# A change to a kernel

A Trainium2 kernel in raw Bass. Each change is traced through the code before it is run; then its result is given, and at the end why.

## The inputs

From the reference program:

~~~python
D_MODEL = 1024
BATCH = 1
SEQ = 1024
DEPTH = 2
DEC_BATCH = 8
DEC_SEQ = 1
PAST_LEN = 1024
PAGE_SIZE = 128
N_A = DEPTH // 2
N_B = DEPTH - N_A
M_HEADS = 4
M_DK = 128
M_DV = 256
M_CHUNK = 64
M_IN = 2 * M_HEADS * M_DK + 2 * M_HEADS * M_DV + 2 * M_HEADS
D_FF = 2816
CONV_W = 3
MLA_HEADS = 16
Q_LORA = 384
KV_LORA = 256
QK_NOPE = 64
QK_ROPE = 32
V_HEAD = 64
ROPE_THETA = 10000.0
Q_BLOCK = 128
ATT_SCALE = (QK_NOPE + QK_ROPE) ** -0.5
EPS = 1e-6
kernel_name = 'yoco_mlstm_mla_convffn_adaln_step'
~~~

The reference program's inputs, by name, type and shape:

~~~text
x_prompt: float32 [1, 1024, 1024]
x_sample: float32 [8, 1, 1024]
state_mlstm_C: float32 [1, 8, 4, 128, 256]
state_mlstm_n: float32 [1, 8, 4, 128]
state_mlstm_m: float32 [1, 8, 4]
state_conv: float32 [2, 8, 2, 2816]
cache_ckv: float32 [80, 128, 256]
cache_kpe: float32 [80, 128, 32]
page_table: int32 [8, 8]
c_prompt: float32 [1, 1024]
c_sample: float32 [8, 1024]
g_norm1: float32 [2, 1024]
g_norm2: float32 [2, 1024]
w_ada: float32 [2, 1024, 6144]
b_ada: float32 [2, 6144]
w_up: float32 [2, 1024, 5632]
w_conv: float32 [2, 3, 2816]
b_conv: float32 [2, 2816]
w_down: float32 [2, 2816, 1024]
w_m_in: float32 [1, 1024, 3080]
b_m_gates: float32 [1, 8]
g_m_head: float32 [1, 4, 256]
w_m_out: float32 [1, 1024, 1024]
g_kv_in: float32 [1024]
w_ada_kv: float32 [1024, 2048]
b_ada_kv: float32 [2048]
w_dkv: float32 [1024, 288]
g_kv: float32 [256]
w_uk: float32 [256, 16, 64]
w_uv: float32 [256, 16, 64]
w_dq: float32 [1, 1024, 384]
g_q: float32 [1, 384]
w_uq: float32 [1, 384, 1536]
w_o: float32 [1, 1024, 1024]
g_final: float32 [1024]
~~~

## The kernel

This version passes the check below. Parts that the changes do not touch are left out, as marked.

~~~python
from contextlib import ExitStack, contextmanager
import concourse.bass as bass
from concourse import mybir
F32 = mybir.dt.float32
F32R = mybir.dt.float32r
I32 = mybir.dt.int32
ALU = mybir.AluOpType
ACT = mybir.ActivationFunctionType
AX = mybir.AxisListType
P = 128
D = 1024
KT = D // P
SEQ = 1024
NS = 8
NT = SEQ + NS
CH = NT // 3
NC9 = NS + 1
HEADS = 4
DV = 256
NCK = SEQ // P
NF = 2816 // P
EPS = 1e-6
MH = 16
KVL = 256
QL = 384
ATT_SCALE = float(64 + 32) ** -0.5
BIG = 1e30
SH1, SC1, GT1, SH2, SC2, GT2 = 0, 8, 16, 24, 32, 40
MODL = 48
SHKV, SCKV = 96, 104
NMOD = 112
G_HEAD, GPH = 4, 3
G_FF = G_HEAD + GPH * HEADS
U_GATES = 0
U_HEAD, UPH = 1, 8
U_FF0 = U_HEAD + HEADS * UPH
FF_UNITS = 3 * NF
U_DKV = U_FF0 + FF_UNITS
U_DQ = U_DKV + 3
U_PAIR = U_DQ + 3
UPP = 6
U_FF1 = U_PAIR + 4 * UPP
NU = U_FF1 + FF_UNITS
T_N0 = 0
T_GATES = 1
T_COLS = 2
T_HEAD, TPH = 3, 22
T_N1 = T_HEAD + HEADS * TPH
T_FF0 = T_N1 + 1
TPF = 12
FF_FILLS = 4 + 10 * TPF + 8
T_N2 = T_FF0 + FF_FILLS
T_DKV = T_N2 + 1
T_DQ = T_DKV + 3
T_CKN = T_DQ + 3
T_QN = T_CKN + 1
T_PAIR, TPP, TP1 = T_QN + 1, 50, 21
TK, TV, TQ, TR = range(4)
T_SAMP = T_PAIR + 4 * TPP
TPS = 4
T_N3 = T_SAMP + NS * TPS
T_FF1 = T_N3 + 1
T_N4 = T_FF1 + FF_FILLS
N_SQ, N_HN = KT, KT + 1
PER = {"dve_m": 32, "act_n": 8, "dve_n": 74, "dve_z": 28}
class Steps:
    def __init__(self, eng, sem):
        self.eng, self.sem, self.base, self.k, self.i, self.per = eng, sem, 0, 0, None, 0
    def done(self, ins):
        ins.then_inc(self.sem, 1)
        self.k += 1
    def sync(self):
        at = self.base + self.k
        self.eng.wait_ge(self.sem, at if self.i is None else self.i * self.per + at)
    def link(self, ins):
        self.done(ins)
        self.sync()
    @contextmanager
    def loop(self, start, end, per):
        self.base += self.k - start * per
        self.k, self.per = 0, per
        with self.eng.Fori(start, end) as i:
            self.i = i
            yield i
            assert self.k == per, (self.k, per)
        self.base += end * per
        self.k, self.i = 0, None
def build(nc, t):
    with ExitStack() as ctx:
        program(nc, t, ctx)
def program(nc, t, ctx):
    def sb(name, shape, dt=F32, scope=ctx):
        return scope.enter_context(nc.sbuf_tensor(name, shape, dt))
    def sem(name):
        return ctx.enter_context(nc.semaphore(name))
    ps = ctx.enter_context(nc.psum_tensor("ps", [P, 8, 512], F32))
    psf = ps[:, :, :].rearrange("p b c -> p (b c)")
    def slot(T):
        s = 3 * (T % 2)
        return ps[:, s:s + 3, 0:CH]
    def flat(T, n, off=0):
        o = 1536 * (T % 2) + off
        return psf[:, o:o + n]
    START, LIMIT = 16512, 229344
    class Region:
        def __init__(self, at):
            self.at = at
        def __call__(self, name, shape, dt=F32):
            n = 4
            for d in shape[1:]:
                n *= d
            n = (n + 31) // 32 * 32
            out = nc.alloc_sbuf_tensor_at(name, shape, dt, offset=self.at)
            self.at += n
            assert self.at <= LIMIT, (name, self.at, LIMIT)
            return out
    R = Region(START)
    x = R("x", [P, KT, NT])
    raw = [R(f"w_raw{j}", [P, KT, P]) for j in range(2)]
    hi = [R(f"w_hi{j}", [P, KT, P], F32R) for j in range(2)]
    lo = [R(f"w_lo{j}", [P, KT, P], F32R) for j in range(2)]
    araw = [R(f"ada_raw{j}", [P, KT, P]) for j in range(2)]
    mod = R("mod", [P, NMOD, NC9])
# ... lines 124 to 133 left out
    BASE = R.at
    R = Region(BASE)
# ... lines 136 to 141 left out
    R.at = o_pair
# ... lines 143 to 165 left out
    Q = Region(o_pair)
    g_, li, lf, m_ = (Q(n, [HEADS, NT]) for n in ("gate_g", "gate_li", "gate_lf", "gate_m"))
    Q = Region(o_hs)
    t3 = Q("gate_cols", [96, SEQ])
    rows = Q("gate_rows", [HEADS, 3, NT])
    Q = Region(o_bc + 4128)
    b_ = Q("gate_b", [HEADS, NT])
    Q = Region(o_bc + 8256)
    reset = Q("gate_reset", [HEADS, SEQ])
    nb = lambda t_, k, n=SEQ: t_[:, k * n:(k + 1) * n]
    M = dict(hnh=hnh_m, hnl=hnl_m, qT=nbuf_m[:, 0:NT], kT=nbuf_m[:, NT:2 * NT],
             vT=nbuf_m[:, 2 * NT:4 * NT].rearrange("p (j n) -> p j n", j=2),
# ... lines 178 to 188 left out
    R = Region(LIMIT - 2 * 4 * KT * P)
    hi.append(R("w_hi2", [P, KT, P], F32R))
    lo.append(R("w_lo2", [P, KT, P], F32R))
    TOP = LIMIT - 2 * 4 * KT * P
    ada_rows.append(Region(TOP - 4096)("ada_rows_f", [NC9, 2, 512]))
    def ffn_buffers(n):
        R = Region(BASE)
# ... lines 196 to 213 left out
    R = Region(BASE)
    B1 = dict(F0, sq=R("norm_squares_f0", [P, 2, SEQ]), acc=R("norm_sum_f0", [P, NT]))
    R = Region(BASE)
    L = {}
# ... lines 218 to 235 left out
    BL = dict(hnh=hn_L[0], hnl=hn_L[1], acc=acc_l, rstd=rstd_l,
# ... lines 237 to 239 left out
    R = Region(o_L)
    sq_l = R("norm_squares_l", [P, 2, SEQ])
    B2 = dict(BL, sq=sq_l, acc=R("norm_sum_l", [P, NT]))
    R = Region(o_L)
    L["cqh"], L["cql"] = R("cq_head", [P, 3, NT], F32R), R("cq_rest", [P, 3, NT], F32R)
    N = dict(qsn=qsn, qsp=qsp, act_per=PER["act_n"], dve_per=PER["dve_n"])
    o_mask = R.at
# ... lines 247 to 256 left out
    R = Region(o_att)
    Z = {}
    Z["wuk"], Z["wuv"] = R("w_uk_turned", [64, MH, KVL]), R("w_uv_plain", [P, 2, SEQ])
    E = Region(BASE)
# ... lines 261 to 267 left out
    Q = Region(o_L)
# ... lines 269 to 301 left out
    dve_step = sem("dve_step")
    full = sem("full")
    sq_ready = sem("sq_ready")
    sq_used = sem("sq_used")
# ... lines 306 to 340 left out
    lat_head = sem("lat_head")
    lat_split = sem("lat_split")
    latent_out = sem("latent_out")
    q_ready = sem("q_ready")
# ... lines 345 to 363 left out
    a_loaded = [sem("a_loaded0"), sem("a_loaded1")]
    free = [sem("free0"), sem("free1")]
    pt_full = [sem("pt_full0"), sem("pt_full1")]
    pt_copied = [sem("pt_copied0"), sem("pt_copied1")]
    kv_loaded = [sem(f"kv_loaded{j}") for j in range(4)]
    A = Steps(nc.scalar, act_step)
    def fl(eng, T, i=0, tper=0):
        eng.wait_ge(full, T + 1 + i * tper)
    def ev(eng, T, i=0, tper=0):
        eng.wait_ge(free[T % 2], T // 2 + 1 + i * (tper // 2))
    def take(T, i=0, tper=0):
        if not (isinstance(i, int) and T // 2 + i * (tper // 2) == 0):
            nc.tensor.wait_ge(free[T % 2], T // 2 + i * (tper // 2))
    def load_unit(u, i=0, per=0, n=KT):
        if not (isinstance(i, int) and u + i * per < 2):
            nc.sync.wait_ge(w_split, u - 1 + i * per)
        at = u + i * per
        nc.sync.dma_start(raw[u % 2][:, 0:n, :], t["w_units"][bass.ds(at, 1), :, 0:n, :]
                          .rearrange("a p k c -> p (a k) c")).then_inc(w_loaded[u % 2], 16)
    def split_unit(u, i, per, free_fill, tper, n=KT):
        pool, s = nc.gpsimd, ring(u + per)
        pool.wait_ge(w_loaded[u % 2], (u // 2 + 1) * 16 + i * (per // 2 * 16))
        if free_fill is not None:
            fl(pool, free_fill, i, tper)
        pool.tensor_tensor(hi[s][:, 0:n, :], raw[u % 2][:, 0:n, :],
                           ones[:, :].unsqueeze(1).to_broadcast([P, n, P]), ALU.mult).then_inc(w_head, 1)
        pool.wait_ge(w_head, u + 1 + i * per)
        pool.tensor_tensor(lo[s][:, 0:n, :], raw[u % 2][:, 0:n, :], hi[s][:, 0:n, :].bitcast(F32),
                           ALU.subtract).then_inc(w_split, 1)
    def ring(u):
        return (u % 2) if u < U_FF0 else (u - U_FF0) % 3
    def load_ada(u, i=0, per=0):
        if not (isinstance(i, int) and u + i * per < 2):
            nc.sync.wait_ge(a_used, u - 1 + i * per)
        at = u + i * per
        nc.sync.dma_start(araw[u % 2][:, :, :], t["ada_units"][bass.ds(at, 1)]
                          .rearrange("a p k c -> p (a k) c")).then_inc(a_loaded[u % 2], 16)
    def pe_ada_units(g, parts, bank, i=0, per=0, before=None):
        pe = nc.tensor
        if 0 in parts and before is not None:
            pe.wait_ge(a_free, before + i * per)
        for a in parts:
            pe.wait_ge(a_loaded[a % 2], (2 * g + a // 2 + 1) * 16 + i * (per * 32))
            for k in range(2):
                mm = pe.matmul(ps[0:NC9, bank, :], sc[:, 2 * a + k, :],
                               araw[a % 2][:, 4 * k:4 * k + 4, :].rearrange("p q c -> p (q c)"),
                               start=(a + k == 0), stop=(a + k == 4 and a == 3))
            mm.then_inc(a_used, 1)
    def dve_ada_rows(g, bank, i=0, per=0):
        nc.vector.wait_ge(a_used, 4 * g + 4 + i * (per * 4))
        nc.vector.tensor_copy(ada_rows[g >= G_FF - 1][:, bank - 6, :], ps[0:NC9, bank, :]).then_inc(a_rows, 1)
    def pe_ada_turn(g, bank, i=0, per=0):
        pe = nc.tensor
        pe.wait_ge(a_rows, g + 1 + i * per)
        for k in range(4):
            mm = pe.matmul(ps[:, bank, k * NC9:(k + 1) * NC9], ada_rows[g >= G_FF - 1][:, bank - 6, k * P:(k + 1) * P],
                           ident[0:NC9, 0:NC9], start=True, stop=True)
        mm.then_inc(a_turned, 1)
    def dve_ada(g, bank, i=0, per=0):
        dve = nc.vector
        dve.wait_ge(a_turned, g + 1 + i * per)
        at = 4 * g + i * (4 * per)
        dve.tensor_tensor(mod[:, bass.ds(at, 4), :],
                          ps[:, bank, 0:4 * NC9].rearrange("p (n c) -> p n c", c=NC9),
                          b_ada[:, bass.ds(at, 4)].unsqueeze(2).to_broadcast([P, 4, NC9]),
                          ALU.add).then_inc(a_free, 1)
    def products(out, wh, wl, xh, xl, cols, first, last):
        for p_, (w, v) in enumerate(((wh, xh), (wh, xl), (wl, xh))):
            for c, (a, b) in enumerate(cols):
                mm = nc.tensor.matmul(out(c), w, v[:, a:b], start=(first and p_ == 0),
                                      stop=(last and p_ == 2))
        return mm
    THIRDS = [(c * CH, (c + 1) * CH) for c in range(3)]
    def pe_up(u, i, per, T, tper, xh, xl, wait_k=None):
        pe, s = nc.tensor, ring(u + per)
        pe.wait_ge(w_split, u + 1 + i * per)
        take(T, i, tper)
        for kt in range(KT):
            if wait_k is not None:
                pe.wait_ge(hn_ready, wait_k + kt)
            mm = products(lambda c: slot(T)[:, c, :], hi[s][:, kt, :], lo[s][:, kt, :],
                          xh[:, kt, :], xl[:, kt, :], THIRDS, kt == 0, kt == KT - 1)
        mm.then_inc(full, 1)
    def pe_down(us, i, per, T, tper, tiles):
        nc.tensor.wait_ge(w_split, us[-1] + 1 + i * per)
        for m in range(KT):
            take(T + m, i, tper)
            for j, (u, (xh, xl)) in enumerate(zip(us, tiles)):
                mm = products(lambda c: slot(T + m)[:, c, :], hi[ring(u + per)][:, m, :],
                              lo[ring(u + per)][:, m, :], xh, xl, THIRDS, j == 0, j == len(us) - 1)
            mm.then_inc(full, 1)
    def dve_add_down(T, i, tper, gate, tmp):
        dve = nc.vector
        for m in range(KT):
# ... lines 458 to 466 left out
            dve.tensor_tensor(tmp[:, m, :], v[:, 2, SEQ - 2 * CH:CH], mod[:, gate + m, 1:NC9],
                              ALU.mult).then_inc(free[(T + m) % 2], 1)
        ev(dve, T + KT - 1, i, tper)
        dve.tensor_tensor(x[:, :, SEQ:NT], x[:, :, SEQ:NT], tmp[:, :, :], ALU.add)\
           .then_inc(x_done, 1)
    def act_squares(n, x_final, B):
        act = nc.scalar
        for k in range(KT):
            x_final(k)
            used = 6 * n + (0 if k < 2 else max(1, k - 2))
            if used:
                act.wait_ge(sq_used, used)
            act.activation(B["sq"][:, k % 2, :], x[:, k, 0:SEQ], ACT.Square).then_inc(sq_ready, 1)
        x_final(KT)
        act.activation(nsm[:, :, :], x[:, :, SEQ:NT], ACT.Square).then_inc(sq_ready, 1)
    def x_in(k):
        nc.scalar.wait_ge(x_loaded, 16 * KT)
    def x_added(xd):
        return lambda k: nc.scalar.wait_ge(x_done, xd + k + 1)
    def pool_sum_squares(n, B):
        pool, acc, sq = nc.gpsimd, B["acc"], B["sq"]
        for k in range(1, KT - 1):
            pool.wait_ge(sq_ready, 9 * n + k + 1)
            if k > 1:
                pool.wait_ge(sq_used, 6 * n + k - 1)
            pool.tensor_tensor(acc[:, 0:SEQ], sq[:, 0, :] if k == 1 else acc[:, 0:SEQ], sq[:, k % 2, :],
                               ALU.add).then_inc(sq_used, 1)
    def dve_sum_samples(n, B):
        nc.vector.wait_ge(sq_ready, 9 * n + 9)
        nc.vector.tensor_reduce(B["acc"][:, SEQ:NT], nsm[:, :, :].rearrange("p k s -> p s k"),
                                AX.X, ALU.add).then_inc(ss_ready, 1)
    SUMS = [(0, 512), (512, SEQ), (SEQ, NT)]
    def pe_total(n, r, T, B):
        pe = nc.tensor
        pe.wait_ge(sq_used, 6 * n + 6)
        take(T)
        for a, b in SUMS[:2]:
            pe.matmul(flat(T, b - a, a), ones[:, :], B["acc"][:, a:b], start=True, stop=False)
        pe.wait_ge(sq_ready, 9 * n + 8)
        for a, b in SUMS[:2]:
            pe.matmul(flat(T, b - a, a), ones[:, :], B["sq"][:, 1, a:b], start=False, stop=True)
        pe.wait_ge(ss_ready, r + 1)
        pe.matmul(flat(T, NS, SEQ), ones[:, :], B["acc"][:, SEQ:NT], start=True, stop=True)\
          .then_inc(full, 1)
    def act_std(T, width, dst):
        act = nc.scalar
        fl(act, T)
        act.activation(dst, flat(T, NT), ACT.Sqrt, scale=1.0 / width, bias=eps[:, 0:1])\
           .then_inc(free[T % 2], 1)
    def dve_norm_out(n, T, gain, scale_tile, shift_tile, B, S, used=None, keep=False):
        dve = nc.vector
# ... lines 518 to 559 left out
    def ff_units():
        fills = [0, 1, 2, 3] + [4, 5, 13, 13, 14, 15]
        return fills
    def sp_ffn(U, ada, l, F):
        def adas(u, i=0):
            if ada is not None:
                for k in range(4):
                    load_ada(u + k, i, 4)
# ... lines 568 to 581 left out
        for k in range(2):
            load_unit(U + 64 + k)
    def pool_ffn(U, T, last):
        fills = ff_units()
        for k in range(4):
            split_unit(U + k, 0, 0, last if k < 3 else T, 0)
        with nc.gpsimd.Fori(1, 11) as i:
            for k in range(6):
                split_unit(U + 4 + k - 6, i, 6, T + fills[4 + k - 3] - 12, 12)
        for k in range(2):
            split_unit(U + 64 + k, 0, 0, T + 9 * 12 + fills[4 + k + 3], 0)
# ... lines 593 to 605 left out
        def down(i, per, tper, U2, T2):
            pe.wait_ge(h_ready, base + 2 * i)
            pe_down([U2, U2 + 1], i, per, T2, tper, [(hh[:, f, :], hl[:, f, :]) for f in range(2)])
# ... lines 609 to 619 left out
    def conv_tile(S_dve, F, f, i, T, tper, hbase):
        dve = nc.vector
        ae, cv, si, ht, hh, hl = F["aext"], F["cv"], F["sil"], F["htmp"], F["hh"], F["hl"]
        w = lambda j: F["cwl"][:, f, j:j + 1]
        a = ae[:, f, :]
        ev(dve, T, i, tper)
# ... lines 626 to 641 left out
        dve.tensor_tensor(ht[:, f, :].rearrange("p (c n) -> p c n", n=CH),
                          si[:, :].rearrange("p (c n) -> p c n", n=CH), slot(T + 1),
                          ALU.mult).then_inc(free[(T + 1) % 2], 1)
    def rest_of_h(F, f, i, hbase):
        nc.vector.wait_ge(hh_ready, hbase + 2 * i + f + 1)
        nc.vector.tensor_tensor(F["hl"][:, f, :], F["htmp"][:, f, :], F["hh"][:, f, :].bitcast(F32),
                                ALU.subtract).then_inc(h_ready, 1)
# ... lines 649 to 680 left out
    def act_ffn(n, layer, T, F):
        act = nc.scalar
        hbase = 22 * layer
        def tile(f, i, T2, tper, first):
# ... lines 685 to 691 left out
            act.activation(F["aext"][:, f, 2:].rearrange("p (c n) -> p c n", n=CH), slot(T2), ACT.Copy)\
               .then_inc(free[T2 % 2], 1)
            act.wait_ge(cv_ready, hbase + 2 * i + f + 1)
            act.activation(F["sil"][:, :], F["cv"][:, :], ACT.Silu).then_inc(sil_ready, 1)
# ... lines 696 to 705 left out
        sp = nc.sync
# ... lines 707 to 713 left out
        def head_loads(h):
            rs = t["row_scratch"][bass.ds(h, 1)]
            sp.dma_start(bc[:, :, :], rs[:, 0:2, :].to_broadcast([P, 2, NT])).then_inc(head_loaded, 16)
            sp.dma_start(bs[:, :], rs[:, 2, SEQ:NT].to_broadcast([P, NS])).then_inc(head_loaded, 16)
            sp.dma_start(M["cs"][:, :, :], t["state_C"][bass.ds(h, 1)].rearrange("h b d v -> d (h b) v"))\
              .then_inc(head_loaded, 16)
            sp.dma_start(M["ns"][:, :], t["state_n"][bass.ds(h, 1)].rearrange("h d b -> d (h b)"))\
              .then_inc(head_loaded, 16)
        def head_outs(h):
            sp.dma_start(t["C_prompt"][bass.ds(h, 1)].rearrange("h d v -> d (h v)"), M["caug"][:, 0:DV])\
              .then_inc(head_out, 16)
            sp.dma_start(t["n_prompt"][bass.ds(h, 1)].rearrange("h d v -> d (h v)"), M["caug"][:, DV:DV + 1])\
              .then_inc(head_out, 16)
            sp.dma_start(t["C_sample"][bass.ds(h, 1)].rearrange("h b d v -> d (h b) v"), M["cs"][:, :, :])\
              .then_inc(head_out, 16)
            sp.dma_start(t["n_sample"][bass.ds(h, 1)].rearrange("h d b -> d (h b)"), M["ns"][:, :])\
              .then_inc(head_out, 16)
        def units(h, ks):
            for k in ks:
                load_unit(U_HEAD + k, h, UPH)
        def ada(h, ks):
            for k in ks:
                load_ada(4 * G_HEAD + k, h, 4 * GPH)
        def rest_of_head(h):
            units(h, range(2, 4))
            ada(h, range(2))
            units(h, range(4, 6))
            ada(h, range(2, 4 * GPH))
            units(h, range(6, 8))
# ... lines 743 to 755 left out
    def pool_mlstm():
        split_unit(0, 0, 0, None, 0)
        fills = [0, 1, 2, 3, 10, 11, 21, 21]
        with nc.gpsimd.Fori(0, HEADS) as h:
            for k in range(UPH):
                if k == 0:
                    f = T_HEAD - 1
                elif k == 1:
                    f = T_HEAD - 1
                else:
                    f = T_HEAD + fills[k - 2]
                split_unit(U_HEAD + k, h, UPH, f, TPH)
    def gate_rows(S, M):
# ... lines 769 to 772 left out
        v = slot(T_GATES)
        c3 = lambda a: a.rearrange("p (c n) -> p c n", n=CH)
        S.done(dve.tensor_scalar(c3(li[:, :]), v[0:HEADS], M["bg"][:, 0:1], None, ALU.add))
        dve.tensor_copy(c3(g[:, :]), v[64:64 + HEADS]).then_inc(free[T_GATES % 2], 1)
        ev(dve, T_GATES)
        S.link(dve.tensor_scalar(g[:, :], g[:, :], M["bg"][:, 1:2], None, ALU.add))
# ... lines 779 to 790 left out
        S.done(dve.memset(M["mp"][:, 0:1], 0.0))
        ck = lambda a: a.rearrange("p (c n) -> p c n", n=P)
        S.done(dve.tensor_copy(M["mp"][:, 1:NCK], ck(m[:, 0:SEQ])[:, 0:NCK - 1, P - 1]))
        S.link(dve.tensor_copy(rows[:, 1, SEQ:NT], rows[:, 0, SEQ:NT]))
# ... lines 795 to 803 left out
        dve.tensor_copy(M["cols"][:, :, :, :].rearrange("p h q c -> p c q h"),
                        flat(T_COLS, SEQ).rearrange("p (c q z) -> p c q z", c=NCK, z=32)[:, :, 0:3, 0:HEADS])\
           .then_inc(free[T_COLS % 2], 1)
    def act_rows(M):
        act = nc.scalar
# ... lines 809 to 820 left out
    def pe_mlstm(M):
# ... lines 822 to 824 left out
        pe.wait_ge(rows_ready, 1)
        take(T_COLS)
        for c in range(NCK):
            mm = pe.transpose(flat(T_COLS, 96, c * P), M["t3"][:, c * P:(c + 1) * P], ident[0:96, 0:96])
        mm.then_inc(full, 1)
        qT, kT, vT, va, p_, wk, qw, ca, hs = (M[n] for n in ("qT", "kT", "vT", "va", "p", "wk", "qw", "caug", "hs"))
        ck = lambda a, c: a[:, c * P:(c + 1) * P]
        with pe.Fori(0, HEADS) as h:
            T = lambda k: T_HEAD + k
# ... lines 834 to 836 left out
            for k, src in ((4, kT[:, :]), (5, vT[:, 0, :]), (6, vT[:, 1, :])):
                ev(pe, T(k - 3), h, TPH)
                take(T(k), h, TPH)
                for c in range(NCK):
                    mm = pe.transpose(flat(T(k), P, c * P), ck(src, c), ident[:, :])
                mm.then_inc(full, 1)
            ev(pe, T(0), h, TPH)
            take(T(7), h, TPH)
            for c in range(NCK):
                mm = pe.matmul(flat(T(7), P, c * P), ck(kT, c), ck(qT, c), start=True, stop=True)
            mm.then_inc(full, 1)
            take(T(8), h, TPH)
            for j in range(2):
                mm = pe.transpose(flat(T(8), P, 1024 + j * P)[0:NS], vT[:, j, SEQ:NT], ident[:, :])
# ... lines 851 to 868 left out
            for j in range(2):
                mm = pe.matmul(flat(T(8), NS, 1024 + 64), ones[:, :], M["sq2"][:, j, :],
                               start=(j == 0), stop=(j == 1))
            mm.then_inc(full, 1)
            for k in (4, 5, 6, 7):
                ev(pe, T(k), h, TPH)
            pe.wait_ge(qw_ready, 1 + h)
            pe_ada_turn(G_HEAD, 6, h, GPH)
            take(T(9), h, TPH)
            for c in range(NCK):
                if c == 4:
# ... lines 880 to 884 left out
                H = flat(T(9), DV + 1, 512 * (c % 2))
# ... lines 886 to 889 left out
                mm = pe.matmul(H, ck(qw, c), ca[:, :], start=False, stop=True)
                mm.then_inc(full if c == NCK - 1 else h_full, 1)
            for k in (4, 5):
                pe_up(U_HEAD + k, h, UPH, T(k + 6), TPH, hnh, hnl)
                if k == 4:
                    pe_ada_turn(G_HEAD + 2, 6, h, GPH)
            for j in range(2):
                take(T(12 + j), h, TPH)
                if j == 0:
                    pe.wait_ge(hs_ready, 2 + 2 * h)
                for c in range(NCK):
                    mm = pe.transpose(flat(T(12 + j), P, c * P), hs[:, c, j * P:(j + 1) * P], ident[:, :])
                mm.then_inc(full, 1)
            pe.wait_ge(hho_ready, 2 + 2 * h)
            pe_down([U_HEAD + 6, U_HEAD + 7], h, UPH, T(14), TPH,
                    [(M["oh"][:, j, :], M["ol"][:, j, :]) for j in range(2)])
    def act_mlstm(M):
        act = nc.scalar
        act_rows(M)
        with A.loop(0, HEADS, M["act_per"]) as h:
            T = lambda k: T_HEAD + k
            c3 = lambda a: a.rearrange("p (c n) -> p c n", n=CH)
            def evac(k, dst, func=ACT.Copy, **kw):
                fl(act, T(k), h, TPH)
                act.activation(c3(dst), slot(T(k)), func, **kw).then_inc(free[T(k) % 2], 1)
            evac(0, M["qT"][:, :], scale=float(P) ** -0.5)
            evac(1, M["kT"][:, :])
# ... lines 917 to 921 left out
            for c in range(NCK):
# ... lines 923 to 926 left out
                else:
                    ins.then_inc(free[T(4) % 2], 1)
            act.wait_ge(head_loaded, 64 + 64 * h)
            for b in range(NS):
# ... lines 931 to 958 left out
    def dve_mlstm(S, M):
# ... lines 960 to 962 left out
        with S.loop(0, HEADS, M["dve_per"]) as h:
            T = lambda k: T_HEAD + k
# ... lines 965 to 985 left out
            for j in range(2):
                fl(dve, T(5 + j), h, TPH)
                dve.tensor_copy(M["va"][:, :, j * P:(j + 1) * P],
                                flat(T(5 + j), SEQ).rearrange("p (c n) -> p c n", n=P))\
                   .then_inc(free[T(5 + j) % 2], 1)
            fl(dve, T(7), h, TPH)
            dve.wait_ge(decay_ready, 1 + h)
            dve.tensor_tensor(M["p"][:, :], flat(T(7), SEQ), M["dm"][:, :, :].rearrange("p c n -> p (c n)"),
                              ALU.mult).then_inc(free[T(7) % 2], 1)
            dve.wait_ge(samp_pe, 1 + 4 * h)
            dve.tensor_copy(M["vs"][:, :], flat(T(8), DV, 1024)[0:NS]).then_inc(samp_dve, 1)
# ... lines 997 to 1023 left out
            dve.wait_ge(samp_dev, 1 + h)
            dve.reciprocal(sd[:, 1, :], M["sv"][:, 1, :]).then_inc(free[T(8) % 2], 1)
            dve_ada(G_HEAD, 6, h, GPH)
            for c in range(NCK):
# ... lines 1028 to 1039 left out
                dve.scalar_tensor_tensor(caug[:, :], caug[:, :], w, flat(T(9), DV + 1, 1024),
                                         ALU.mult, ALU.add)\
                   .then_inc(c_upd if c < NCK - 1 else free[T(9) % 2], 1)
            dve_ada_rows(G_HEAD + 2, 6, h, GPH)
            hs, hd, hv = M["hs"], M["hd"], M["hv"]
# ... lines 1045 to 1062 left out
            for j in range(2):
# ... lines 1064 to 1067 left out
                dve.scalar_tensor_tensor(of[:, j, 0:SEQ], flat(T(12 + j), SEQ), M["ghl"][:, j:j + 1],
                                         M["so"][:, j, 0:SEQ], ALU.mult, ALU.mult)\
                   .then_inc(free[T(12 + j) % 2], 1)
                ev(dve, T(12 + j), h, TPH)
                S.sync()
# ... lines 1073 to 1080 left out
    HALVES = [(0, 512), (512, 1024)]
    GROUPS = [(n, k0, min(4, n % 8 + 1 - k0)) for n in range(16) for k0 in range(0, n % 8 + 1, 4)]
    NG = len(GROUPS)
    def pool_mla():
        for k in range(3):
            split_unit(U_DKV + k, 0, 0, T_FF0 + FF_FILLS - 1 if k < 2 else T_FF0 + FF_FILLS - 1, 0)
        for k in range(3):
            split_unit(U_DQ + k, 0, 0, T_DKV + k, 0)
        fl(nc.gpsimd, T_DQ + 2)
        used = [TR, TV, TP1 + TR, TP1 + TV, 49, 49]
        with nc.gpsimd.Fori(0, 4) as i:
            for k in range(UPP):
                f = used[k - 3] if k >= 3 else used[k + 3] - TPP
                split_unit(U_PAIR + k, i, UPP, T_PAIR + f, TPP, 2 if k in (1, 3) else KT)
    def sp_mla():
        for k in range(3):
            load_unit(U_DKV + k)
        for k in range(3):
            load_unit(U_DQ + k)
        with nc.sync.Fori(0, 4) as i:
            for k in range(UPP):
                load_unit(U_PAIR + k, i, UPP, 2 if k in (1, 3) else KT)
    def pe_latent(B, L):
        for n, u, T in ((2, U_DKV, T_DKV), (3, U_DQ, T_DQ)):
            for k in range(3):
                pe_up(u + k, 0, 0, T + k, 0, B["hnh"], B["hnl"], 9 * n + 2 if k == 0 else None)
        pe = nc.tensor
        for r, T, sums in ((3, T_CKN, L["ck_sum"]), (4, T_QN, L["cq_sum"])):
            pe.wait_ge(ss_ready, r + 1)
            take(T)
            for a, b in SUMS:
                mm = pe.matmul(flat(T, b - a, a), ones[:, :], sums[:, a:b], start=True, stop=True)
            mm.then_inc(full, 1)
    def latent_squares(S, T, raw_, tiles, sums, two):
        dve = nc.vector
        for k in range(tiles):
            ev(dve, T + k)
        S.done(dve.tensor_tensor(two, raw_[:, 1, :], raw_[:, 1, :], ALU.mult))
        S.link(dve.tensor_tensor(sums, raw_[:, 0, :], raw_[:, 0, :], ALU.mult))
        S.link(dve.tensor_tensor(sums, sums, two, ALU.add))
        if tiles == 3:
            S.link(dve.tensor_tensor(two, raw_[:, 2, :], raw_[:, 2, :], ALU.mult))
            S.link(dve.tensor_tensor(sums, sums, two, ALU.add))
        dve.sem_inc(ss_ready, 1)
    def latent_split(S, T, raw_, tiles, gcol, rstd, xh, xl, first):
        dve = nc.vector
        ev(dve, T)
        S.link(dve.reciprocal(rstd, rstd))
        for k in range(tiles):
            dve.scalar_tensor_tensor(raw_[:, k, :], raw_[:, k, :], gcol(k), rstd, ALU.mult, ALU.mult)\
               .then_inc(lat_ready, 1)
        for k in range(tiles):
            dve.wait_ge(lat_head, first + k + 1)
            S.done(dve.tensor_tensor(xl[:, k, :], raw_[:, k, :], xh[:, k, :].bitcast(F32), ALU.subtract))
        S.sync()
        dve.sem_inc(lat_split, 1)
    def act_latent_raw(T, raw_, tiles):
        act = nc.scalar
        for k in range(tiles):
            fl(act, T + k)
            act.activation(raw_[:, k, :].rearrange("p (c n) -> p c n", n=CH), slot(T + k), ACT.Copy)\
               .then_inc(free[(T + k) % 2], 1)
    def act_latent_head(T, raw_, tiles, std, xh, first):
        act = nc.scalar
        act_std(T, tiles * P, std)
        for k in range(tiles):
            act.wait_ge(lat_ready, first + k + 1)
            act.activation(xh[:, k, :], raw_[:, k, :], ACT.Copy).then_inc(lat_head, 1)
    def dve_latent(S, B, L):
        dve = nc.vector
        T = T_DKV + 2
        cos, sin, ta, tb = L["cos"], L["sin"], L["ta0"], L["tb0"]
        c3 = lambda a: a.rearrange("p (c n) -> p c n", n=CH)
        fl(dve, T)
        S.done(dve.tensor_tensor(c3(ta[64:96, :]), slot(T)[64:96], c3(cos[64:96, :]), ALU.mult))
        dve.tensor_tensor(c3(tb[64:96, :]), slot(T)[96:128], c3(sin[96:128, :]), ALU.mult)\
           .then_inc(free[T % 2], 1)
        ev(dve, T)
        S.sync()
        S.link(dve.tensor_tensor(L["kpr"][64:96, :], ta[64:96, :], tb[64:96, :], ALU.add))
        S.done(dve.tensor_copy(L["kps"][:, :], L["kpr"][64:96, SEQ:NT]))
        dve_norm_out(3, T_N2, 2, MODL + SC1, MODL + SH1, B, S, T_DKV + 2, keep=True)
        dve.wait_ge(hn_ready, 9 * 4)
        latent_squares(S, T_DKV, L["ckr"], 2, L["ck_sum"], L["sqt"])
        latent_squares(S, T_DQ, L["cqr"], 3, L["cq_sum"], L["sqt"])
        latent_split(S, T_CKN, L["ckr"], 2, lambda k: gn[:, 5, k:k + 1], L["ck_sum"],
                     L["ckh"], L["ckl"], 0)
        S.link(dve.tensor_copy(L["cks"][:, :, :], L["ckr"][:, :, SEQ:NT]))
        dve.sem_inc(latent_out, 1)
        latent_split(S, T_QN, L["cqr"], 3, lambda k: gn[:, 5, 2 + k:3 + k], L["cq_sum"],
                     L["cqh"], L["cql"], 2)
    def pe_attention(L, N):
        pe = nc.tensor
        ckh, ckl, cqh, cql = L["ckh"], L["ckl"], L["cqh"], L["cql"]
        pe.wait_ge(lat_split, 1)
        with pe.Fori(0, 4) as i:
            for pp in range(2):
                T = lambda k: T_PAIR + 21 * pp + k
                u = U_PAIR + 2 * pp
                pe.wait_ge(w_split, u + 1 + i * UPP)
                s = ring(u)
                take(T(TK), i, TPP)
                for kt in range(2):
                    mm = products(lambda c: flat(T(TK), 512, 512 * c), hi[s][:, 6 + kt, :],
                                  lo[s][:, 6 + kt, :], ckh[:, kt, :], ckl[:, kt, :], HALVES,
                                  kt == 0, kt == 1)
                mm.then_inc(full, 1)
                s = ring(u + 1)
                pe.wait_ge(w_split, u + 2 + i * UPP)
                take(T(TV), i, TPP)
                for j in range(NCK):
                    tk = slice(j * P, (j + 1) * P)
                    for kt in range(2):
                        for p_, (a, b) in enumerate(((ckh, hi), (ckh, lo), (ckl, hi))):
                            mm = pe.matmul(flat(T(TV), P, j * P), a[:, kt, tk], b[s][:, kt, :],
                                           start=(kt + p_ == 0), stop=(kt == 1 and p_ == 2))
                mm.then_inc(full, 1)
                if pp == 0:
                    pe.wait_ge(lat_split, 2)
                s = ring(u)
                for part in range(2):
                    take(T(TQ + part), i, TPP)
                    for kt in range(3):
                        mm = products(lambda c: flat(T(TQ + part), 512 if c < 2 else NS, 512 * c),
                                      hi[s][:, 3 * part + kt, :], lo[s][:, 3 * part + kt, :],
                                      cqh[:, kt, :], cql[:, kt, :], HALVES + [(SEQ, NT)],
                                      kt == 0, kt == 2)
                    mm.then_inc(full, 1)
                ev(pe, T(TQ), i, TPP)
                pe.wait_ge(q_ready, 1 + pp + 2 * i)
                pair = lambda n: n + pp * 16
                def scores(n):
                    e, qt = n // 8, n % 8
                    take(T(4 + n), i, TPP)
                    w = (qt + 1) * P
                    for c in range(0, w, 512):
                        mm = pe.matmul(flat(T(4 + n), min(512, w - c), c),
                                       N["q"][0:96, e, qt * P:(qt + 1) * P],
                                       N["k"][0:96, e, c:min(w, c + 512)], start=True, stop=True)
                    mm.then_inc(full, 1)
                def turn(n):
                    ev(pe, T(4 + n), i, TPP)
                    for g, (gn_, k0, m) in enumerate(GROUPS):
                        if gn_ == n:
                            if g >= 2:
                                pe.wait_ge(pt_copied[g % 2], g // 2 + pp * NG // 2 + i * NG)
                            for k in range(m):
                                mm = pe.transpose(ps[:, 6 + g % 2, k * P:(k + 1) * P],
                                                  N["pex"][:, n % 2, (k0 + k) * P:(k0 + k + 1) * P],
                                                  ident[:, :])
                            mm.then_inc(pt_full[g % 2], 1)
                def values(n):
                    e, qt = n // 8, n % 8
                    if n >= 2:
                        pe.wait_ge(o_free, pair(n - 1) + 32 * i)
                    if n == 0:
                        ev(pe, T(TV), i, TPP)
                    o = ps[:, 2 + 3 * (n % 2), 0:64]
                    for g, (gn_, k0, m) in enumerate(GROUPS):
                        if gn_ == n:
                            pe.wait_ge(pt_copied[g % 2], g // 2 + 1 + pp * NG // 2 + i * NG)
                            for k in range(m):
                                mm = pe.matmul(o, N["pt"][:, g % 4, k * P:(k + 1) * P],
                                               N["v"][:, k0 + k, e * 64:(e + 1) * 64],
                                               start=(k0 + k == 0), stop=(k0 + k == qt))
                    mm.then_inc(o_full, 1)
                scores(0)
                for n in range(17):
                    if n < 15:
                        scores(n + 1)
                    if n < 16:
                        turn(n)
                    if n:
                        values(n - 1)
                pe.wait_ge(o_free, pair(16) + 32 * i)
                take(T(20), i, TPP)
                for qt in range(NCK):
                    mm = pe.transpose(flat(T(20), P, qt * P), N["att"][:, qt, :], ident[:, :])
                mm.then_inc(full, 1)
            T = lambda k: T_PAIR + k
            pe.wait_ge(w_split, U_PAIR + 6 + i * UPP)
            ev(pe, T(41), i, TPP)
            for m in range(KT):
                take(T(42 + m), i, TPP)
                for pp in range(2):
                    s = ring(U_PAIR + 4 + pp)
                    mm = products(lambda c: flat(T(42 + m), 512, 512 * c), hi[s][:, m, :], lo[s][:, m, :],
                                  N["ath"][:, pp, :], N["atl"][:, pp, :], HALVES, pp == 0, pp == 1)
                mm.then_inc(full, 1)
    def act_attention(N):
        act = nc.scalar
        q, k_ = N["q"], N["k"]
        with A.loop(0, 4, N["act_per"]) as i:
            for pp in range(2):
                T = lambda k: T_PAIR + 21 * pp + k
                fl(act, T(TK), i, TPP)
                A.done(act.activation(k_[0:64, 0, :], flat(T(TK), SEQ)[0:64], ACT.Copy))
                act.activation(k_[0:64, 1, :], flat(T(TK), SEQ)[64:128], ACT.Copy)\
                   .then_inc(free[T(TK) % 2], 1)
                fl(act, T(TQ), i, TPP)
                for e in range(2):
                    A.done(act.activation(q[0:64, e, :], flat(T(TQ), SEQ)[64 * e:64 * e + 64], ACT.Copy,
                                          scale=ATT_SCALE))
                    ins = act.activation(N["qsn"][:, bass.ds(4 * i + 2 * pp + e, 1), :],
                                         flat(T(TQ), NS, SEQ)[64 * e:64 * e + 64].unsqueeze(1),
                                         ACT.Copy, scale=ATT_SCALE)
                    if e:
                        ins.then_inc(free[T(TQ) % 2], 1)
                    else:
                        A.done(ins)
                pair = lambda n: n + pp * 16
                def exps(n):
                    w = (n % 8 + 1) * P
                    act.wait_ge(nm_ready, pair(n + 1) + 32 * i)
                    if n >= 2:
                        g = [j for j, gr in enumerate(GROUPS) if gr[0] == n - 2][-1]
                        act.wait_ge(pt_full[g % 2], g // 2 + 1 + pp * NG // 2 + i * NG)
                    act.activation(N["pex"][:, n % 2, 0:w], flat(T(4 + n), w), ACT.Exp,
                                   bias=N["nm"][:, n % 2:n % 2 + 1], accum_out=N["rs"][:, n % 4:n % 4 + 1])\
                       .then_inc(free[T(4 + n) % 2], 1)
                exps(0)
                for n in range(16):
                    if n < 15:
                        exps(n + 1)
                    copy_group(act, n, 0, i, pp, N)
                fl(act, T(20), i, TPP)
                act.activation(N["ath"][:, pp, :], flat(T(20), SEQ), ACT.Copy).then_inc(at_head, 1)
    def copy_group(eng, n, side, i, pp, N):
        for g, (gn_, k0, m) in enumerate(GROUPS):
            if gn_ == n and g % 2 == side:
                eng.wait_ge(pt_full[side], g // 2 + 1 + pp * NG // 2 + i * NG)
                if g >= 4:
                    eng.wait_ge(o_full, GROUPS[g - 4][0] + 1 + pp * 16 + 32 * i)
                dst, src = N["pt"][:, g % 4, 0:m * P], ps[:, 6 + side, 0:m * P]
                ins = eng.tensor_copy(dst, src) if side else eng.activation(dst, src, ACT.Copy)
                ins.then_inc(pt_copied[side], 1)
    def dve_attention(S, L, N):
        dve = nc.vector
        q, k_, ta, tb = N["q"], N["k"], N["ta"], N["tb"]
        for e in range(2):
            S.done(dve.tensor_copy(k_[64:96, e, :], L["kpr"][64:96, 0:SEQ]))
        with S.loop(0, 4, N["dve_per"]) as i:
            for pp in range(2):
                T = lambda k: T_PAIR + 21 * pp + k
                fl(dve, T(TV), i, TPP)
                dve.tensor_copy(N["v"][:, :, :].rearrange("p j c -> p (j c)"), flat(T(TV), SEQ))\
                   .then_inc(free[T(TV) % 2], 1)
                fl(dve, T(TR), i, TPP)
                S.done(dve.scalar_tensor_tensor(ta[:, :], flat(T(TR), NT)[0:64], ATT_SCALE,
                                                L["cos"][0:64, :], ALU.mult, ALU.mult))
                dve.scalar_tensor_tensor(tb[:, :], flat(T(TR), NT)[64:128], ATT_SCALE,
                                         L["sin"][64:128, :], ALU.mult, ALU.mult)\
                   .then_inc(free[T(TR) % 2], 1)
                ev(dve, T(TR), i, TPP)
                S.sync()
                for e in range(2):
                    r = slice(32 * e, 32 * e + 32)
                    S.done(dve.tensor_tensor(q[64:96, e, :], ta[r, 0:SEQ], tb[r, 0:SEQ], ALU.add))
                    S.done(dve.tensor_tensor(N["qsp"][:, bass.ds(4 * i + 2 * pp + e, 1), :],
                                             ta[r, SEQ:NT].unsqueeze(1), tb[r, SEQ:NT].unsqueeze(1),
                                             ALU.add))
                S.sync()
                dve.sem_inc(q_ready, 1)
                pair = lambda n: n + pp * 16
                def row_max(n):
                    qt = n % 8
                    fl(dve, T(4 + n), i, TPP)
                    d = flat(T(4 + n), P, qt * P)
                    S.link(dve.tensor_tensor(d, d, N["amask"][:, :], ALU.add))
                    dve.tensor_reduce(N["nm"][:, n % 2:n % 2 + 1], flat(T(4 + n), (qt + 1) * P), AX.X,
                                      ALU.max, negate=True).then_inc(nm_ready, 1)
                def out(n):
                    e, qt = n // 8, n % 8
                    ev(dve, T(4 + n), i, TPP)
                    S.link(dve.reciprocal(N["ri"][:, n % 2:n % 2 + 1], N["rs"][:, n % 4:n % 4 + 1]))
                    dve.wait_ge(o_full, pair(n + 1) + 32 * i)
                    dve.tensor_scalar(N["att"][:, qt, e * 64:(e + 1) * 64], ps[:, 2 + 3 * (n % 2), 0:64],
                                      N["ri"][:, n % 2:n % 2 + 1], None, ALU.mult).then_inc(o_free, 1)
                row_max(0)
                for n in range(17):
                    if n < 15:
                        row_max(n + 1)
                    if n < 16:
                        copy_group(dve, n, 1, i, pp, N)
                    if n:
                        out(n - 1)
                dve.wait_ge(at_head, 1 + pp + 2 * i)
                dve.tensor_tensor(N["atl"][:, pp, :], flat(T(20), SEQ), N["ath"][:, pp, :].bitcast(F32),
                                  ALU.subtract).then_inc(free[T(20) % 2], 1)
            for m in range(KT):
                T42 = T_PAIR + 42 + m
                fl(dve, T42, i, TPP)
                dve.scalar_tensor_tensor(x[:, m, 0:SEQ], flat(T42, SEQ), mod[:, MODL + GT1 + m, 0:1],
                                         x[:, m, 0:SEQ], ALU.mult, ALU.add).then_inc(free[T42 % 2], 1)
    def sp_samples(Z):
        sp = nc.sync
        def load(b, j):
            for g in range(NCK):
                page = sp.value_load(Z["pt"][0:1, bass.ds(b * NCK + g, 1)], min_val=0, max_val=t["n_phys"] - 1)
                sp.dma_start(Z["kc"][j][:, g, :], t["cache_ckv"][bass.ds(page, 1)]
                             .rearrange("a p c -> p (a c)")).then_inc(kv_loaded[j], 16)
                sp.dma_start(Z["kp"][j][:, g, :], t["cache_kpe"][bass.ds(page, 1)]
                             .rearrange("a p c -> p (a c)")).then_inc(kv_loaded[j], 16)
        last = T_PAIR + 3 * TPP + TP1
        ev(sp, last + TR)
        sp.dma_start(Z["pt"][:, :], t["page_table"]).then_inc(pages_in, 16)
        sp.wait_ge(pages_in, 16)
        for j in range(2):
            load(j, j)
        fl(sp, T_PAIR + 4 * TPP - 1)
        sp.dma_start(Z["wuk"][:, :, :], t["w_ukT"]).then_inc(samp_w, 16)
        sp.dma_start(Z["wuv"][:, :, :], t["w_uv"]).then_inc(samp_w, 16)
        for j in range(2, 4):
            load(j, j)
        with sp.Fori(1, NS // 4) as i:
            for j in range(4):
                sp.wait_ge(z_ol, 4 * i + j - 3)
                load(4 * i + j, j)
    Z_OT = P + MH
    Z_OL = Z_OT + 2 * MH
    KVL16 = 16 * 2 * NCK
    TS = 4 * TPS
    def pe_two_sequences(hp, i, Z):
        pe = nc.tensor
        for j in range(2):
            T = lambda k: T_SAMP + 8 * hp + 3 * j + k
            kc, kp = Z["kc"][2 * hp + j], Z["kp"][2 * hp + j]
            pe.wait_ge(kv_loaded[2 * hp + j], KVL16 + KVL16 * i)
            for a in range(2):
                take(T(a), i, TS)
                for g in range(NCK):
                    if a == 1 and g == NCK - 1:
                        take(T(2), i, TS)
                    mm = pe.transpose(flat(T(a), P, g * P), kc[:, g, a * P:(a + 1) * P], ident[:, :])
                mm.then_inc(full, 1)
            for g in range(NCK):
                mm = pe.transpose(flat(T(2), P, g * P)[0:32], kp[:, g, :], ident[:, :])
            mm.then_inc(full, 1)
        for j in range(2):
            T = T_SAMP + 8 * hp + 6 + j
            pe.wait_ge(z_qb, 1 + j + 2 * hp + 4 * i)
            take(T, i, TS)
            if j == 0:
                ev(pe, T_SAMP + 8 * hp + 1, i, TS)
            cT, kT = Z["cT"][j], Z["kT"][j]
            for (c0, c1) in ((0, 512), (512, 1024), (1024, 1025)):
                o = flat(T, c1 - c0, c0)[0:MH]
                pe.matmul(o, Z["qb"][:, j, 0, :], cT[:, 0, c0:c1], start=True, stop=False)
                pe.matmul(o, Z["qb"][:, j, 1, :], cT[:, 1, c0:c1], start=False, stop=False)
                mm = pe.matmul(o, Z["qpb"][:, j, :], kT[:, c0:c1], start=False, stop=True)
            mm.then_inc(full, 1)
        for j in range(2):
            T, kc, pr = T_SAMP + 8 * hp + 6 + j, Z["kc"][2 * hp + j], Z["pr"][j]
# ... lines 1434 to 1455 left out
    def pe_samples(Z, L, N):
# ... lines 1457 to 1478 left out
        for m in range(KT):
            u = NMOD + m
            pe.wait_ge(a_loaded[u % 2], (u // 2 + 1) * 16)
            for kt in range(KT):
                mm = pe.matmul(ps[:, 6, m * NS:(m + 1) * NS], araw[u % 2][:, kt, :], Z["at"][:, kt, :],
                               start=(kt == 0), stop=(kt == KT - 1))
            mm.then_inc(a_used, 1)
    def act_samples(Z):
        act = nc.scalar
        c = lambda T, a, i, dst, src: (fl(act, T, i, TS),
                                       act.activation(dst, src, ACT.Copy).then_inc(free[T % 2], 1))
        with act.Fori(0, NS // 4) as i:
            for hp in range(2):
                for j in range(2):
                    T = lambda k: T_SAMP + 8 * hp + 3 * j + k
# ... lines 1494 to 1496 left out
                for j in range(2):
                    T = T_SAMP + 8 * hp + 6 + j
                    act.wait_ge(z_nm, 1 + j + 2 * hp + 4 * i)
                    act.activation(Z["pr"][j][:, :], flat(T, SEQ + 1)[0:MH], ACT.Exp, bias=Z["nm"][:, j:j + 1],
                                   accum_out=Z["rs"][:, j:j + 1]).then_inc(free[T % 2], 1)
    def dve_samples(S, Z, L, N):
        dve = nc.vector
# ... lines 1504 to 1508 left out
        with S.loop(0, NS // 4, Z["dve_per"]) as i:
            for hp in range(2):
# ... lines 1511 to 1518 left out
                for j in range(2):
                    T = T_SAMP + 8 * hp + 6 + j
# ... lines 1521 to 1585 left out
    def _(pool):
        pool.wait_ge(ones_ready, 2)
        pool_sum_squares(0, B0)
        pool_mlstm()
        pool_sum_squares(1, B1)
        pool_ffn(U_FF0, T_FF0, T_N1 - 1)
        pool_sum_squares(2, B2)
        pool_mla()
        pool_sum_squares(3, B3)
        pool_ffn(U_FF1, T_FF1, T_PAIR + 4 * TPP - 1)
        pool_sum_squares(4, F1)
    @block.scalar
    def _(act):
# ... lines 1599 to 1616 left out
        act_latent_head(T_CKN, L["ckr"], 2, L["ck_sum"], L["ckh"], 0)
        act_latent_head(T_QN, L["cqr"], 3, L["cq_sum"], L["cqh"], 2)
        act.wait_ge(latent_out, 1)
        act.dma_start(t["ckv_out"], L["ckr"][:, :, :]).then_inc(out_done, 16)
# ... lines 1621 to 1624 left out
        act_samples(Z)
        act_squares(3, lambda k: ev(act, T_PAIR + 42 + k + 3 * TPP) if k < KT else act.wait_ge(x_done, 136), B3)
        act_std(T_N3, D, F1["rstd"][:, :])
        act_norm_out(4, MODL + SH2, F1)
# ... lines 1629 to 1653 left out
    def _(dve):
        S = Steps(dve, dve_step)
# ... lines 1656 to 1688 left out
_OUT = [("y", (128, 8, 1032)), ("C_prompt", (4, 128, 256)), ("n_prompt", (4, 128, 1)), ("m_prompt", (4, 1)),
        ("C_sample", (4, 8, 128, 256)), ("n_sample", (4, 128, 8)), ("m_sample", (4, 8)),
        ("conv_out", (2, 128, 22, 10)), ("conv_prev", (2, 128, 22, 8)), ("ckv_out", (128, 2, 1032)), ("kpe_out", (32, 1032))]
def kernel(**a):
# ... lines 1693 to 1699 left out
    def up(w):
        return tr(w.reshape(8, 128, -1, 128), (2, 1, 0, 3))
    def down(w):
        return w.reshape(-1, 128, 8, 128)
    def feat(v):
        v = v.reshape(v.shape[:-1] + (-1, 128))
        return tr(v, (v.ndim - 1, v.ndim - 2) + tuple(range(v.ndim - 2)))
# ... lines 1707 to 1714 left out
    def ffn(l):
        ug, dn = up(a["w_up"][l]), down(a["w_down"][l])
        out = []
        for r in range(11):
            a0, g0, a1, g1 = (ug[j:j + 1] for j in (2 * r, 22 + 2 * r, 2 * r + 1, 23 + 2 * r))
            out += [a0, g0] + ([dn[2 * r - 2:2 * r]] if r else []) + [a1, g1]
        return out + [dn[20:22]]
# ... lines 1722 to 1730 left out
    for i in range(4):
        for pp in range(2):
            hs = slice(4 * i + 2 * pp, 4 * i + 2 * pp + 2)
            n = wuq[:, :, hs, 0:64].reshape(3, 128, 128)
            r = wuq[:, :, hs, 64:96].reshape(3, 128, 64)
# ... lines 1736 to 1744 left out
    def groups(w):
        return tr(w.reshape(4, 2, 128, -1, 512), (3, 0, 2, 1, 4)).reshape(-1, 128, 8, 128)
# ... lines 1747 to 1782 left out
    for n, v in arrays.items():
        v = _np.ascontiguousarray(v)
        feed["in_" + n] = v
        t[n] = nc.dram_tensor("in_" + n, v.shape, _mybir.dt.from_np(v.dtype), kind="ExternalInput").ap()
    for n, s in _OUT:
        t[n] = nc.dram_tensor("out_" + n, s, _mybir.dt.float32, kind="ExternalOutput").ap()
    t["row_scratch"] = nc.dram_tensor("row_scratch", (4, 3, 1032), _mybir.dt.float32, kind="Internal").ap()
# ... lines 1790 to 1804 left out
~~~

## The check

Each version is built for the chip and then run in the instruction-level simulator with its race detector on. The run must end, and the outputs must be finite and agree with the reference within bounds. A version can fail by a data race, a semaphore race, a deadlock, NaN or inf, wrong values, a read of memory that it has not written, or a refusal by the build. The simulator fills memory that was never written with NaN and refuses most reads of bytes that still belong to an earlier tile.

## Change 1, to the kernel above

~~~diff
--- before.py
+++ after.py
@@ -55,7 +55,7 @@
 T_CKN = T_DQ + 3
 T_QN = T_CKN + 1
 T_PAIR, TPP, TP1 = T_QN + 1, 50, 21
-TK, TV, TQ, TR = range(4)
+TK, TQ, TR, TV = range(4)
 T_SAMP = T_PAIR + 4 * TPP
 TPS = 4
 T_N3 = T_SAMP + NS * TPS
@@ -1185,6 +1185,16 @@
                                   lo[s][:, 6 + kt, :], ckh[:, kt, :], ckl[:, kt, :], HALVES,
                                   kt == 0, kt == 1)
                 mm.then_inc(full, 1)
+                if pp == 0:
+                    pe.wait_ge(lat_split, 2)
+                for part in range(2):
+                    take(T(TQ + part), i, TPP)
+                    for kt in range(3):
+                        mm = products(lambda c: flat(T(TQ + part), 512 if c < 2 else NS, 512 * c),
+                                      hi[s][:, 3 * part + kt, :], lo[s][:, 3 * part + kt, :],
+                                      cqh[:, kt, :], cql[:, kt, :], HALVES + [(SEQ, NT)],
+                                      kt == 0, kt == 2)
+                    mm.then_inc(full, 1)
                 s = ring(u + 1)
                 pe.wait_ge(w_split, u + 2 + i * UPP)
                 take(T(TV), i, TPP)
@@ -1195,17 +1205,6 @@
                             mm = pe.matmul(flat(T(TV), P, j * P), a[:, kt, tk], b[s][:, kt, :],
                                            start=(kt + p_ == 0), stop=(kt == 1 and p_ == 2))
                 mm.then_inc(full, 1)
-                if pp == 0:
-                    pe.wait_ge(lat_split, 2)
-                s = ring(u)
-                for part in range(2):
-                    take(T(TQ + part), i, TPP)
-                    for kt in range(3):
-                        mm = products(lambda c: flat(T(TQ + part), 512 if c < 2 else NS, 512 * c),
-                                      hi[s][:, 3 * part + kt, :], lo[s][:, 3 * part + kt, :],
-                                      cqh[:, kt, :], cql[:, kt, :], HALVES + [(SEQ, NT)],
-                                      kt == 0, kt == 2)
-                    mm.then_inc(full, 1)
                 ev(pe, T(TQ), i, TPP)
                 pe.wait_ge(q_ready, 1 + pp + 2 * i)
                 pair = lambda n: n + pp * 16
@@ -1322,9 +1321,6 @@
         with S.loop(0, 4, N["dve_per"]) as i:
             for pp in range(2):
                 T = lambda k: T_PAIR + 21 * pp + k
-                fl(dve, T(TV), i, TPP)
-                dve.tensor_copy(N["v"][:, :, :].rearrange("p j c -> p (j c)"), flat(T(TV), SEQ))\
-                   .then_inc(free[T(TV) % 2], 1)
                 fl(dve, T(TR), i, TPP)
                 S.done(dve.scalar_tensor_tensor(ta[:, :], flat(T(TR), NT)[0:64], ATT_SCALE,
                                                 L["cos"][0:64, :], ALU.mult, ALU.mult))
@@ -1341,6 +1337,9 @@
                                              ALU.add))
                 S.sync()
                 dve.sem_inc(q_ready, 1)
+                fl(dve, T(TV), i, TPP)
+                dve.tensor_copy(N["v"][:, :, :].rearrange("p j c -> p (j c)"), flat(T(TV), SEQ))\
+                   .then_inc(free[T(TV) % 2], 1)
                 pair = lambda n: n + pp * 16
                 def row_max(n):
                     qt = n % 8
@@ -1383,6 +1382,7 @@
                              .rearrange("a p c -> p (a c)")).then_inc(kv_loaded[j], 16)
         last = T_PAIR + 3 * TPP + TP1
         ev(sp, last + TR)
+        fl(sp, last + TV)
         sp.dma_start(Z["pt"][:, :], t["page_table"]).then_inc(pages_in, 16)
         sp.wait_ge(pages_in, 16)
         for j in range(2):
~~~

### Trace

1. The diff, in order.
 - `TK, TQ, TR, TV = range(4)`: TQ 2→1, TR 3→2, TV 1→3. This moves PSUM slots, `full` and `free[*]` targets, and Pool's `used` list.
 - `pe_attention`: TQ/TR products and `lat_split` ≥ 2 go before the TV product.
 - The old TQ/TR block is removed, with its `s = ring(u)`.
 - `dve_attention`: the `N["v"]` copy moves from before the TR work to after `q_ready`.
 - `sp_samples`: `fl(sp, last + TV)` is added after `ev(sp, last + TR)`.

2. Numbers. T_N1 = 91, T_FF0 = 92, T_N2 = 224, T_DKV = 225, T_CKN = 231, T_QN = 232, T_PAIR = 233. Trip i=0, pp=0: TK 233, TQ 234, TR 235, TV 236, first score 237. pp=1: 254, 255, 256, 257, 258. Even fills use banks 0-2, odd ones 3-5. TPP = 50 keeps parity on every trip. PE issues TK, TQ, TR, TV, each with one `full` increment, so `fl` at T+1 names the right fill. Matmuls complete in program order by the Trainium skill's TensorE page.

3. Does PE block in the new order? take(234) needs `free[0]` ≥ 117, from 232, freed by `act_std(T_QN)`. take(235) needs 233, freed by ACT's second k copy. take(236) needs 234, freed by ACT's e=1 `qsn` copy. None needs TV. `lat_split` 2 comes from `dve_latent`, before `dve_attention` starts, and depends on no fill after T_QN. No cycle here.

4. DVE: `fl(TR)` ≥ 236, two products, `free[1]` reaches 118, `ev(dve, 235)` ≥ 118, adds, `q_ready`, then `fl(TV)` ≥ 237 and the copy frees 236. PE issues TV before it waits for `q_ready`; scores(0) takes 237 on 235; scores(1) takes 238 on 236. DVE reaches the v copy without any score. The chain ends.

5. Could another increment meet a `free` wait early? Odd: ACT frees 233, DVE 235, ACT 237. Even: ACT 232 and 234, DVE 236, ACT 238. Each fill is taken only after the previous one of its parity is freed, so the increments are serial. At pp=1, 255 takes on 253, freed by the DVE `atl` operation; 257 takes on 255. The count rises by 25 per parity per trip, equal to tper // 2.

6. Are q and k complete before scores(0)? `ev(pe, T(TQ))` is ≥ 118 on `free[0]`, from ACT's last q/qsn activation. k's copies were formerly on the same parity as TQ; now take(235) waits on 233's free, raised by the k e=1 copy. The first k half and q halves precede on ACT's strict FIFO. The DVE halves are covered by `S.sync()` before `q_ready`.

7. Is v safe? The first read is in values(0), behind `ev(pe, T(TV))` ≥ 119 on `free[0]`, raised by the copy. The old v's readers, values(15) of the previous pair, precede PE's new TV fill, and DVE waits for that fill.

8. Banks 2 and 5 also hold `o = ps[:, 2 + 3 * (n % 2), 0:64]`. The 8-column sample parts of TQ and TR now sit in banks 2 and 5 for pp=0, in 5 and 2 for pp=1. Before values(0), take(236) has seen TQ freed and take(237) TR freed; at pp=1, take(257) and take(258) do. Backwards, the `o_free` pair(16) wait precedes T(20), so outputs 14 and 15 are read before the next TQ. TV needs only two banks.

9. Weights. U_PAIR = 105, rings 0,1,2,0,1,2. Pool's k=3 overwrites unit 0 after `used[0] = TR`, the last fill reading unit 0. k=4 waits TV = 236, the reader of unit 1. k=5 waits TP1+TR, k=0 of the next trip TP1+TV, unit 3's reader. The retained `s` is ring(u) for TQ/TR; `s = ring(u + 1)` follows. TV at pp=1 needs unit 3, whose split needs only fill 235.

10. Step counts: the v copy uses no `S.done`, so 74 stands. The ta/tb writes no longer follow `fl(TV)`, but they feed persistent loop buffers beside ckh/ckl, which TV reads on all four trips; a layout sharing them would already break later trips.

11. `sp_samples`: last = 404. Formerly `ev` 407 implied TV 405 done. Now `ev` 406 gives `free[0]` ≥ 204, TR read by DVE including cos/sin; TV's reads of ckh/ckl are not covered by that. The added `fl` at 407, `full` ≥ 408, covers them, and through take(407) also the freeing of TQ. SP's unit loads are already issued, so PE can reach 407. The Z addresses are in omitted lines; the last readers of the latents are covered whatever they are.

12. Nothing fails. Riskiest is the page load over the latents while TV multiplies; `fl(sp, last + TV)` closes it. Next is bank 2/5 reuse, closed by take(236) and take(237). The forecast is that the check passes.

Verdict before the run: it passes the check (chance of passing: 94 in 100).

### Result

The version passed the check.

## Why change 1 passed

A near version failed with a data race:

~~~text
RaceCondition: Single-core race (core 0)
WRITE(pages_ckv0_185) without proper synchronization with prior op READ(ck_head_149) which is PE instruction #10718, but this WRITE is only synchronized with PE instructions through #10713. The current op is SDMA packets on HWDGE queue of SP (qSPDynamicHW) engines 0,1,2,3,4,5,6,7,8,9,10,11,12,13,14,15 (#301 on engine 0).
Prior Instruction I-6753 :  PE Matmult out=[dt.float32@ps_set+1536:[[4096, 128], [1, 128]]] in=[dt.float32r@w_lo0_54_set+128:[[1024, 128], [1, 128]], dt.float32r@ck_head_149_set+1032:[[2064, 128], [1, 128]]] start_tensor_calc=False stop_tensor_calc=False tile_size=(128, 128) tile_position=(0, 0) 
[cut]
~~~

From that version to this one:

~~~diff
--- before.py
+++ after.py
@@ -1383,4 +1383,5 @@
         last = T_PAIR + 3 * TPP + TP1
         ev(sp, last + TR)
+        fl(sp, last + TV)
         sp.dma_start(Z["pt"][:, :], t["page_table"]).then_inc(pages_in, 16)
         sp.wait_ge(pages_in, 16)
~~~

The riskiest place is the first page load in `sp_samples`. Its destination shares SBUF bytes with the compressed latents: the near message pairs a WRITE of `pages_ckv0_185` with a READ of `ck_head_149`.

The last pair starts at fill 404. In the old order TV was 405 and TR was 407, so `ev(sp, last + TR)` also put the page DMA behind TV's reads. The reorder makes TR 406 and TV 407, so the same wait names `free[0]` ≥ 204 and says nothing about TV.

The near version lacks only `fl(sp, last + TV)`. The PE read in its message fits TV of that pair. The output at `ps_set+1536` is the odd slot, `w_lo0` is ring slot 0 of unit 126, and `ck_head_149_set+1032` is `kt == 1`. That makes it the fifth matmul of the fill. The write was ordered only through #10713, likely TR's last matmul.

With the line, SP waits for `full` ≥ 408. TV's last matmul raises that count, and matmuls complete in program order by the Trainium skill's TensorE page. The rule, from the message and the code: a DMA over reused bytes must wait for the last fill that reads them.

On a chip. No chip run of this version is shown, and a pass in the simulator leaves that open.

The trace in hindsight. The forecast was right. Step 11 decided it: it found that `ev` on 406 does not cover TV's latent reads and that `full` ≥ 408 does. The near run confirms that this line is needed.

The recount holds: T_PAIR 233, last 404, `free[0]` ≥ 204, 25 fills per parity per trip, and rings 0, 1, 2, 0, 1, 2 from unit 105. The samples are in banks 2 and 5.



Step 10 rests on left-out allocations for where `ta` and `tb` lie, and step 11 leaves the Z addresses open. The near message settles that the first page buffer overlaps `ck_head`. The pass settles for this simulated run that the moved TR work and bank reuse are ordered.

To carry over. When fills are reordered, look for every wait elsewhere that stood for "the last fill" under its old name, here a DMA into reused SBUF. Check that it still covers the fill that now reads those bytes last.
